# A change to a kernel

A Trainium2 kernel in Tile for eight cores. Each change is traced through the code before it is run; then its result is given, and at the end why.

## The inputs

From the reference program:

~~~python
D_MODEL = 1024
BATCH = 1
SEQ = 1024
DEPTH = 2
CTX_LEN = 256
GRID_W = 64
ROPE_BASE = 10000.0
NORM_EPS = 1e-6
NEG_INF = -1e30
A_HEADS = 8
A_KV_HEADS = 2
A_HEAD_DIM = 64
A_WIDTH = A_HEADS * A_HEAD_DIM
A_KV_WIDTH = A_KV_HEADS * A_HEAD_DIM
WINDOW = 128
A_BLOCK = 128
B_GROUPS = 8
B_WIDTH = D_MODEL // 2
B_GROUP_DIM = B_WIDTH // B_GROUPS
CHUNK = 128
EVEN_MIX = A_WIDTH + B_WIDTH
EVEN_SPLITS = [A_WIDTH, A_WIDTH + A_KV_WIDTH, A_WIDTH + 2 * A_KV_WIDTH,
               A_WIDTH + 2 * A_KV_WIDTH + B_WIDTH, A_WIDTH + 2 * A_KV_WIDTH + 2 * B_WIDTH]
EVEN_IN = A_WIDTH + 2 * A_KV_WIDTH + 2 * B_WIDTH + EVEN_MIX
C_HEADS = 16
C_NOPE = 64
C_ROPE = 32
C_V = 64
Q_RANK = 256
KV_RANK = 128
C_WIDTH = C_HEADS * C_V
ODD_SPLITS = [Q_RANK, Q_RANK + KV_RANK, Q_RANK + KV_RANK + C_ROPE]
ODD_IN = Q_RANK + KV_RANK + C_ROPE + C_WIDTH
Q_BLOCK = 128
N_EVEN = (DEPTH + 1) // 2
N_ODD = DEPTH // 2
kernel_name = 'hybrid_dit_window_gmlp_mla'
_drawn_inputs = setup_float32
def setup_float32(seed: int = 0) -> dict:
    key = jax.random.key(0)
    ks = jax.random.split(key, 24)
    f32 = jnp.float32
    def nrm(k, shape, s=1.0):
        return jax.random.normal(k, shape, f32) * s
    def w(k, shape, fan_in, g=1.0):
        return nrm(k, shape, g * fan_in ** -0.5)
    def gain(k, shape):
        return 1.0 + nrm(k, shape, 0.05)
    return {
        'x': nrm(ks[0], (BATCH, SEQ, D_MODEL)),
        'c': nrm(ks[1], (BATCH, D_MODEL)),
        'ctx': nrm(ks[2], (BATCH, CTX_LEN, D_MODEL)),
        'c_ctx': nrm(ks[3], (D_MODEL,)),
        'norm_g': gain(ks[4], (DEPTH, D_MODEL)),
        'w_ada': w(ks[5], (DEPTH, D_MODEL, 3 * D_MODEL), D_MODEL, 0.5),
        'b_ada': nrm(ks[6], (DEPTH, 3 * D_MODEL), 0.02),
        'w_in0': w(ks[7], (N_EVEN, D_MODEL, EVEN_IN), D_MODEL),
        'sink0': nrm(ks[8], (N_EVEN, A_HEADS), 0.5),
        'gm_ln_g': gain(ks[9], (N_EVEN, B_WIDTH)),
        'gm_ln_b': nrm(ks[10], (N_EVEN, B_WIDTH), 0.02),
        'gm_ws': w(ks[11], (N_EVEN, B_GROUPS, CHUNK, CHUNK), CHUNK),
        'gm_bs': 1.0 + nrm(ks[12], (N_EVEN, B_GROUPS, CHUNK), 0.02),
        'w_out0': w(ks[13], (N_EVEN, EVEN_MIX, D_MODEL), EVEN_MIX),
        'w_in1': w(ks[14], (N_ODD, D_MODEL, ODD_IN), D_MODEL),
        'q_norm': gain(ks[15], (N_ODD, Q_RANK)),
        'w_qb': w(ks[16], (N_ODD, Q_RANK, C_HEADS * (C_NOPE + C_ROPE)), Q_RANK),
        'kv_norm': gain(ks[17], (N_ODD, KV_RANK)),
        'w_kvb': w(ks[18], (N_ODD, KV_RANK, C_HEADS * (C_NOPE + C_V)), KV_RANK),
        'w_out1': w(ks[19], (N_ODD, C_WIDTH, D_MODEL), C_WIDTH),
        'final_g': gain(ks[20], (D_MODEL,)),
    }
def setup_float32(seed=0):
    import zlib
    import numpy as np
    out = dict(_drawn_inputs(seed))
    spreads = {}
    factors = {'ctx': 6.076,
     'norm_g': 4.853,
     'b_ada': 4.366,
     'sink0': 8.0,
     'gm_ln_g': 8.0,
     'gm_ln_b': 8.0,
     'gm_bs': 8.0,
     'q_norm': 8.0,
     'w_qb': 3.225,
     'kv_norm': 8.0}
    for name, (base, spread) in spreads.items():
        noise = np.random.default_rng([zlib.crc32(name.encode()), seed]).standard_normal(out[name].shape)
        drawn = base * np.exp(spread * noise) if base else spread * noise
        out[name] = __import__('jax').numpy.asarray(drawn.astype(out[name].dtype))
    for name, factor in factors.items():
        out[name] = (out[name] * factor).astype(out[name].dtype)
    return out
def setup_inputs():
    return {k: jnp.asarray(v).astype(jnp.bfloat16) for k, v in setup_float32(0).items()}
~~~

## The kernel

This version passes the check below. Parts that the changes do not touch are left out, as marked.

~~~python
from contextlib import ExitStack
import numpy as np
import ml_dtypes
from concourse import mybir
import concourse.bass as bass
F32, F16, BF = mybir.dt.float32, mybir.dt.float16, mybir.dt.bfloat16
ACTF = mybir.ActivationFunctionType
ALU = mybir.AluOpType
AX = mybir.AxisListType
G8 = [list(range(8))]
ALL = ("core_a", "core_b", "hbm")
# ... lines 12 to 21 stand in the diff
V0 R0.2 S1.0 VC0 W14 N0 QP2 M0 R1.0 MC0 QB2 W3 S1.1 GM2 QC2.1 QC2.0 T0.0 W4 R1.1 T0.1 E0.0 S1.2 QA3 E0.1 T0.2 W5 R1.2 E0.2 T0.3 S2.0 N1 QP3 E0.3 W8
GM1 M1 T0.4 MC1 R2.0 QB3 E0.4 W12 S2.1 QC3.1 QC3.0 T1.0 R2.1 T1.1 W13 E1.0 S2.2 A0 E1.1 R2.2 T1.2 W2 S3.0 E1.2 N2 B0 M2 T1.3 R3.0 MC2 GB0 T1.4 E1.3
S3.1 E1.4 W6 T2.0 R3.1 GT0 S3.2 T2.1 E2.0 A1 W11 E2.1 R3.2 T2.2 S4.0 E2.2 N3 GM0 W15 M3 T2.3 R4.0 MC3 T2.4 E2.3 S4.1 W10 E2.4 T3.0 B1 S4.2 R4.1 E3.0
T3.1 XT0 A2 XC0 E3.1 R4.2 T3.2 XG0 S5.0 E3.2 N4 B2 M4 T3.3 R5.0 C0 MC4 T3.4 E3.3 S5.1 E3.4 Y0 R5.1 S5.2 YS0 T4.0 R5.2 T4.1 E4.0 F0 S6.0 FV0 E4.1 N5
FP0 M5 T4.2 R6.0 MC5 T4.3 E4.2 S6.1 E4.3 Z0 T4.4 R6.1 T5.0 E4.4 ZG0 S6.2 E5.0 T5.1 A3 R6.2 E5.1 T5.2 B3 T5.3 E5.2 N6 A4 E5.3 M6 T5.4 B4 MC6 XT1 S7.0
XC1 E5.4 S7.1 XG1 R7.0 A5 T6.0 C1 B5 T6.1 E6.0 R7.1 XT2 Y1 XC2 E6.1 XG2 T6.2 YS1 T6.3 E6.2 C2 F1 S7.2 E6.3 FV1 T6.4 R7.2 FP1 E6.4 N7 Z1 M7 MC7 Y2 ZG1
# ... lines 28 to 34 stand in the diff
        "ctx": (None, ALL, None),
        "w_ada": (None, None, ALL),
        "b_ada": (None, ALL),
        "w_qb": (None, None, ALL),
        "w_kvb": (None, None, ALL),
    }
def _rope_tables(pos_row, pos_col, d):
    half = d // 2
    inv = 10000.0 ** (-np.arange(half // 2, dtype=np.float32) / (half // 2))
# ... lines 44 to 46 left out
    return np.cos(ang).T, np.sin(ang).T
def _rot(d):
    half = d // 2
    q = half // 2
    r = np.zeros((d, d), np.float32)
    for b in (0, half):
# ... lines 53 to 56 left out
def _tables():
# ... lines 58 to 70 left out
    sel = np.zeros((128, 2, 96), np.float16)
    for h in range(2):
        for j in range(32):
            sel[32 * h + j, h, 64 + j] = 1.0
            sel[64 + 32 * h + j, h, 64 + j] = 1.0
    for p in range(8):
# ... lines 77 to 90 left out
        mk[p, :, 256:384] = prev.T
        mk[p, :, 384:512] = nxt.T
# ... lines 93 to 95 left out
    return ii, sel, cs.astype(f), kp.astype(f), mk.astype(ml_dtypes.bfloat16), q1.astype(f)
def kernel(tc, ins, outs):
    nc = tc.nc
    V, S, P, T, D = nc.vector, nc.scalar, nc.gpsimd, nc.tensor, nc.sync
    mm = T.matmul
    act = S.activation
    tid, tsel, tcs, tkp, tmk, tq1 = (nc.inline_tensor(t, name=f"tab{i}") for i, t in enumerate(_tables()))
    x, ctx = ins["x"], ins["ctx"]
    with tc.sbuf_pool(name="sb", bufs=1) as sb, ExitStack() as es_late, ExitStack() as es_early:
# ... lines 105 to 108 left out
        def t1(shape, dt, name):
            return (sb if name in BASE else cur[0]).tile(shape, dt, name=name)
        def pt(tag, shape=(128, 512), dt=F32):
            return ps.tile(list(shape), dt, name="p_" + tag, tag=tag, bufs={"s": 3, "st": 3, "o": 2}[tag])
# ... lines 113 to 115 left out
        if True:
            pidv = V.partition_id()
            cc = t1([16, 128], BF, "cc")
            P.dma_start(out=cc[0:8, :], in_=ins["c"][0, :].rearrange("(a b) -> a b", b=128))
            P.dma_start(out=cc[8:16, :], in_=ins["c_ctx"][:].rearrange("(a b) -> a b", b=128))
            cb = t1([22, 128], BF, "cb")
            cb2 = t1([3, 128], BF, "cb2")
            tid_s = t1([128, 384], F16, "tid_s")
# ... lines 124 to 126 left out
            D.dma_start(out=xt[:], in_=x[0])
            S.dma_start(out=tid_s[:], in_=tid[:])
            D.dma_start(out=wada[0][:], in_=ins["w_ada"][0].rearrange("(k p) n -> p k n", p=128))
            S.preload_act_table_set("gelu_and_others")
            D.dma_start(out=cb[0:6, :], in_=ins["b_ada"][:, :].rearrange("l (a b) -> (l a) b", b=128))
            D.dma_start(out=cb[6:22, :], in_=ins["norm_g"][:, :].rearrange("l (a b) -> (l a) b", b=128))
            D.dma_start(out=xo[:], in_=ctx[0])
            ident, rot64, identb = tid_s[:, 0:128], tid_s[:, 128:256], tid_s[:, 256:384].bitcast(BF)
            W0 = ins["w_in0"][0].rearrange("(k p) n -> p k n", p=128)
            W = ins["w_out0"][0].rearrange("(i p) n -> p i n", p=128)
            W1 = ins["w_in1"][0].rearrange("(k p) n -> p k n", p=128)
# ... lines 138 to 142 left out
            wo0 = t1([128, 8, 1024], BF, "wo0")
            w1 = t1([128, 8, 1440], BF, "w1")
            D.dma_start(out=wkv[:], in_=W0[:, :, 512:768])
            D.dma_start(out=cb2[0:2, :], in_=ins["q_norm"][:, :].rearrange("l (a b) -> (l a) b", b=128))
            D.dma_start(out=cb2[2:3, :], in_=ins["kv_norm"][:, :])
            pid = D.partition_id()
            cs0 = t1([128, 256], F16, "cs0")
            D.dma_start(out=cs0[:], in_=tcs[bass.ds(pid, 1), :, :].rearrange("a p f -> (a p) f"))
            tmk_s = t1([128, 512], BF, "tmk_s")
            D.dma_start(out=tmk_s[:], in_=tmk[bass.ds(pid, 1), :, :].rearrange("a p f -> (a p) f"))
            held, held_b, held_c = [], [], []
            held.append(D.dma_start(out=wq[:], in_=W0[:, :, 0:512]))
            sinkB = t1([128, 8], BF, "sinkB")
            sinkC = t1([128, 2], BF, "sinkC")
            held.append(D.dma_start(out=sinkB[:], in_=ins["sink0"][0].partition_broadcast(128)))
            for i in range(4):
                held.append(D.dma_start(out=sinkC[32 * i : 32 * i + 32, :], in_=ins["sink0"][0, i::4].partition_broadcast(32)))
            lnG = t1([128, 512], BF, "lnG")
            lnB = t1([128, 512], BF, "lnB")
            held.append(D.dma_start(out=lnG[:], in_=ins["gm_ln_g"][0].partition_broadcast(128)))
            held.append(D.dma_start(out=wvv[:, 0:4, :], in_=W0[:, 0:4, 1280:1792]))
            held_b.append(D.dma_start(out=wvv[:, 4:8, :], in_=W0[:, 4:8, 1280:1792]))
            held_b.append(D.dma_start(out=wada[1][:], in_=ins["w_ada"][1].rearrange("(k p) n -> p k n", p=128)))
            held_b.append(D.dma_start(out=wu[:], in_=W0[:, :, 768:1280]))
            held_c.append(D.dma_start(out=lnB[:], in_=ins["gm_ln_b"][0].partition_broadcast(128)))
            wsn = t1([128, 8, 128], BF, "wsn")
# ... lines 169 to 177 stand in the diff
            D.dma_start(out=w1[:, :, 0:416], in_=W1[:, :, 0:416])
            D.dma_start(out=wo0[:, :, 512:1024], in_=W[:, :, 512:1024])
            tkp_s = t1([128, 128], F16, "tkp_s")
            D.dma_start(out=tkp_s[64:128, :], in_=tkp[bass.ds(pid, 1), :, :].rearrange("a p f -> (a p) f"))
            wqb = t1([128, 2, 192], BF, "wqb")
            D.dma_start(out=wqb[:], in_=ins["w_qb"][0].rearrange("(k p) n -> p k n", p=128))
            wkvb = t1([128, 256], BF, "wkvb")
            D.dma_start(out=wkvb[:], in_=ins["w_kvb"][0])
            D.dma_start(out=w1[:, :, 416:1440], in_=W1[:, :, 416:1440])
            sel = t1([128, 2, 96], F16, "sel")
            D.dma_start(out=sel[:], in_=tsel[:])
            cs1 = t1([128, 1024], F16, "cs1")
            D.dma_start(out=cs1[:], in_=tq1[:])
        def after(insts, dep, why):
            for i in insts:
                tc.add_manual_dep(i.ins, dep.ins.name, mybir.DependencyInfo(mybir.DependencyClass.Sync, mybir.DependencyReason.DATA), reason=why)
        def order(b, a):
            tc.add_manual_dep(b.ins, a.ins.name, mybir.DependencyInfo(mybir.DependencyClass.NoSync, mybir.DependencyReason.DATA), reason="order")
        half = t1([128, 8], F32, "half")
        P.memset(half[:], -0.5)
        eps_t = t1([128, 1], F32, "eps_t")
        P.memset(eps_t[:], EPS)
        ones_b = t1([128, 128], BF, "ones_b")
        P.memset(ones_b[:], 1.0)
        zw = t1([128, 512], BF, "zw")
        P.memset(zw[:], 0.0)
# ... lines 204 to 215 left out
        def warm(tile, n, rhs):
            for _ in range(n):
                mm(tile, zw[:, 0:128], rhs, start=True, stop=True)
        wt = pt("s")
        warm(wt[:], 5, zw[:])
        xts = ((xt, 128), (xo, 32))
        scr = [wk.tile([128, 1024], BF, name="scr") for _ in range(2)]
        xns = [wk.tile([128, 1024], F16, name="xn") for _ in range(2)]
        ssq = t1([128, 2], F32, "ssq")
        rsd = t1([128, 2], F32, "rsd")
        hT = t1([128, 8, 160], F16, "hT")
        xT = t1([128, 8, 160], BF, "xT")
        def x_rs(i):
            t, r = xts[i]
# ... lines 230 to 236 stand in the diff
        V.tensor_copy(cT[:], pcc[:])
        th = t1([128, 16], F32, "thc")
# ... lines 239 to 245 stand in the diff
        V.tensor_copy(cbT[:, 16:38], pcb[:, 16:38])
        M = [t1([128, 8, 6], F32, f"M{l}") for l in range(2)]
        def ada_mm(l, pm):
            for j in range(3):
                for k in range(8):
                    mm(pm[:, 2 * j : 2 * j + 2], wada[l][:, k, 128 * j : 128 * j + 128], cond[:, k : 16 : 8], start=(k == 0), stop=(k == 7))
        def ada_out(l, pm):
            m = t1([128, 6], F32, f"m{l}")
            bias = cbT[:, 16 + 3 * l : 19 + 3 * l].unsqueeze(2).to_broadcast([128, 3, 2])
            mi = V.scalar_tensor_tensor(out=m[:].rearrange("p (j s) -> p j s", s=2), in0=pm[:].rearrange("p (j s) -> p j s", s=2), scalar=0.5, in1=bias, op0=ALU.mult, op1=ALU.add)
            return m, mi
        def gather(pairs):
            with tc.collective(replica_groups=G8, shared_outs=[o for o, _ in pairs], sems=len(pairs)) as cc:
                incs = [cc.remote_dma_broadcast_einops(o, i, remote_sem=cc.sems[n], repeat="R p f -> S p R f") for n, (o, i) in enumerate(pairs)]
                trig = cc.last_trigger
                for n, (o, _) in enumerate(pairs):
                    cc.wait_inc(cc.sems[n], incs[n], acquire=[o])
            return trig
        def ada_cols(l):
            mv = M[l][:].rearrange("p r (j s) -> p (r j) s", s=2)
            A = t1([128, 8, 2], F32, f"A{l}")
            for s in range(2):
                V.scalar_tensor_tensor(out=A[:, :, s], in0=mv[:, 8:16, s], scalar=1.0, in1=cbT[:, 22 + 8 * l : 30 + 8 * l], op0=ALU.add, op1=ALU.mult)
            return A, mv[:, 0:8, :], mv[:, 16:24, :]
        pm0 = pt("o", (128, 6))
        ada_mm(0, pm0)
        m0, m0i = ada_out(0, pm0)
        gather([(M[0][:], m0[:])])
# ... lines 274 to 292 stand in the diff
        for k in range(8):
            if k in (3, 4, 5):
                act(hT[:, k, 0:128], hT[:, k, 0:128], ACTF.Identity, scale=A0[:, k, 0:1], bias=B0[:, k, 0:1])
            else:
                (P if k >= 6 else V).tensor_scalar(out=hT[:, k, 0:128], in0=hT[:, k, 0:128], scalar1=A0[:, k, 0:1], scalar2=B0[:, k, 0:1], op0=ALU.mult, op1=ALU.add)
        kvx = t1([128, 2, 160], F16, "kvx")
        kv_all = t1([128, 8, 2, 160], F16, "kv_all")
        pk0 = pt("s", (128, 160))
        for k in range(8):
            mm(pk0[:], wkv[:, k, 0:128], hT[:, k, :], start=(k == 0), stop=(k == 7))
        kraw = t1([128, 128], F16, "kraw")
        S.copy(kraw[:], pk0[:, 0:128])
        V.tensor_copy(kvx[:, 0, 128:160], pk0[:, 128:160])
        pv0 = pt("st", (128, 160))
        for k in range(8):
            mm(pv0[:], wkv[:, k, 128:256], hT[:, k, :], start=(k == 0), stop=(k == 7))
        pkr = pt("s", (128, 128))
        mm(pkr[:], rot64, kraw[:], start=True, stop=True)
        S.copy(kvx[:, 1, :], pv0[:])
        kt1 = t1([128, 128], F16, "kt1")
        kt2 = t1([128, 128], F16, "kt2")
        V.tensor_tensor(out=kt1[:], in0=kraw[:], in1=cs0[:, 0:128], op=ALU.mult)
        V.tensor_tensor(out=kt2[:], in0=pkr[:], in1=cs0[:, 128:256], op=ALU.mult)
# ... lines 316 to 322 stand in the diff
        qt1 = t1([128, 4, 128], F16, "qt1")
        qt2 = t1([128, 4, 128], F16, "qt2")
        mxs = t1([128, 8, 2], F32, "mxs")
        mxc = t1([128, 2], F32, "mxc")
        mx8 = t1([128, 8], F32, "mx8")
        nm = t1([128, 10], F16, "nm")
        es = t1([128, 10], F32, "es")
        gv = [t1([128, 512], F16, f"gv{j}") for j in range(2)]
        vvc = t1([128, 4, 32], F16, "vvc")
# ... lines 332 to 335 left out
        brs = t1([128, 2], F32, "brs")
        wsT = t1([128, 8, 128], BF, "wsT")
        wsT2 = t1([128, 8, 32], BF, "wsT2")
        cat = t1([128, 8, 160], F16, "cat")
        aR = t1([128, 8, 64], F16, "aR")
        acR = t1([128, 2, 2, 64], F16, "acR")
        den = t1([128, 10], F32, "den")
        rin = t1([128, 10], F32, "rin")
        pat = t1([128, 4, 128], F16, "pat")
# ... lines 345 to 352 stand in the diff
        def o_KS(a, d):
            for j, sl in enumerate(wins):
                for g in range(2):
                    V.tensor_copy(kW[g][rows[g], 128 * j : 128 * j + 128], kv_all[rows[g], sl, 0, 0:128].rearrange("p a f -> p (a f)"))
        def o_VS(a, d):
            for j, sl in enumerate(wins):
                V.tensor_copy(vsel[:, j, :], kv_all[:, sl, 1, 0:128].rearrange("p a f -> p (a f)"))
        def o_KC(a, d):
            for g in range(2):
                S.copy(kC[g][rows[g], :].rearrange("p (r f) -> p r f", f=32), kv_all[rows[g], :, 0, 128:160])
        def o_VC(a, d):
            S.copy(vsel[:, 2:4, :].rearrange("p a f -> p (a f)").rearrange("p (r f) -> p r f", f=32), kv_all[:, :, 1, 128:160])
        def o_Q(hf, d):
            lv["Q", hf] = pq = pt("o", (128, 2, 160))
            for i in range(2):
                for k in range(8):
                    for g in range(2):
                        c = 256 * g + 64 * (2 * hf + i)
                        mm(pq[rows[g], i, :], wq[:, k, c : c + 64], hT[:, k, :], start=(k == 0), stop=(k == 7), tile_position=(0, 64 * g), skip_group_check=True)
        def o_QS(hf, d):
            S.mul(qs[:, 2 * hf : 2 * hf + 2, :], lv["Q", hf][:], 0.125)
# ... lines 374 to 376 left out
        def o_QX(hf, d):
            h2 = slice(2 * hf, 2 * hf + 2)
            V.tensor_tensor(out=qt1[:, h2, :], in0=qs[:, h2, 0:128], in1=cs0[:, 0:128].unsqueeze(1).to_broadcast([128, 2, 128]), op=ALU.mult)
        def o_QY(hf, d):
            h2 = slice(2 * hf, 2 * hf + 2)
            V.tensor_tensor(out=qt2[:, h2, :], in0=lv["QR", hf][:], in1=cs0[:, 128:256].unsqueeze(1).to_broadcast([128, 2, 128]), op=ALU.mult)
# ... lines 383 to 386 left out
        def o_QC(hf, d):
            h2 = slice(2 * hf, 2 * hf + 2)
            for g in range(2):
                S.copy(qC[g][rows[g], h2, :], qs[rows[g], h2, 128:160])
        def o_SC(a, d):
            lv["SC"] = psc = pt("o", (128, 2, 256))
            for g in range(2):
                mm(psc[:, g, :], qC[g][:].rearrange("p i q -> p (i q)"), kC[g][:], start=True, stop=True)
        def o_RC(a, d):
            V.tensor_reduce(out=mxc[:], in_=lv["SC"][:], axis=AX.X, op=ALU.max)
        def o_S(h, d):
# ... lines 398 to 400 left out
            mm(pa[:, 0:256], identb, tmk_s[:, 0:256], start=False, stop=True, skip_group_check=True)
            mm(pa[:, 384:512], qA[g][:, i, :], kC[g][:, 0:128], start=True, stop=True, skip_group_check=True)
        def o_R(h, d):
            V.tensor_reduce(out=mxs[:, h, 0:1], in_=lv["S", h][:], axis=AX.X, op=ALU.max)
        def o_SB(g, d):
            lv["SB", g] = pb = pt("st", (128, 4, 128))
# ... lines 407 to 419 left out
        def o_NP(g, d):
            lv["NP", g] = pm_ = pt("s")
            for i in range(4):
                mm(pm_[:, 128 * i : 128 * i + 128], nm[:, 4 * g + i : 4 * g + i + 1].to_broadcast([128, 128]), ident, start=True, stop=True)
        def o_NQ(g, d):
            r = one_rows[g]
            S.copy(qA[g][r : r + 1, :, :], lv["NP", g][r : r + 1, :].rearrange("p (i q) -> p i q", i=4))
        def o_NC(g, d):
            lv["NC", g] = pt("o", (128, 128))
            mm(lv["NC", g][:], nm[:, 8 + g : 9 + g].to_broadcast([128, 128]), ident, start=True, stop=True)
# ... lines 430 to 432 left out
        def o_VT(a, d):
            if a == 0:
                lv["VT0"] = pvt = pt("st", (128, 4, 128), F16)
                for j in range(4):
                    T.transpose(pvt[:, j, :], vsel[:, j, :], ident)
            else:
                lv["VT1"] = pvo = pt("st", (128, 128), F16)
                T.transpose(pvo[:], kvx[:, 1, 0:128], ident)
        def o_VA(a, d):
            if a == 0:
                pvt = lv["VT0"]
                S.copy(vx[:, 0:2, :, 0:64], pvt[:, 0:2].rearrange("p b (g c) -> p b g c", g=2))
                S.copy(vx[:, 3:5, :, 0:64], pvt[:, 2:4].rearrange("p b (g c) -> p b g c", g=2))
            else:
                S.copy(vx[:, 2, :, 0:64], lv["VT1"][:].rearrange("p (g c) -> p g c", g=2))
        def o_VVC(a, d):
            lv["VVC"] = pvc = pt("o", (128, 4, 32))
            for j in range(4):
                for k in range(8):
                    mm(pvc[:, j, :], wvv[:, k, 128 * j : 128 * j + 128], hT[:, k, 128:160], start=(k == 0), stop=(k == 7))
        def o_GVC(a, d):
            lv["GVC"] = act(vvc[:], lv["VVC"][:], ACTF.Gelu)
        def o_AD(a, d):
            lv["AD"] = pt("o", (128, 6))
            ada_mm(1, lv["AD"])
        def o_AM(a, d):
            lv["m1"], lv["AM"] = ada_out(1, lv["AD"])
        def o_XV(a, d):
            gather([(vvc_all[:].rearrange("p r a f -> p r (a f)"), vvc[:].rearrange("p a f -> p (a f)")), (M[1][:], lv["m1"][:])])
            for i_ in ("GVC", "AM"):
                after(held_c, lv[i_], "exchange goes first")
        def o_VV(a, d):
            lv["VV"] = pvv = pt("st")
            for k in range(8):
                mm(pvv[:], hT[:, k, 0:128], wvv[:, k, :], start=(k == 0), stop=(k == 7))
        def o_GVV(a, d):
            act(gv[0][:], lv["VV"][:], ACTF.Gelu)
        def o_U(a, d):
            lv["U", a] = pu = pt("st", (128, 2, 160))
            for i in range(2):
                for k in range(8):
                    c = 128 * (2 * a + i)
                    mm(pu[:, i, :], wu[:, k, c : c + 128], hT[:, k, :], start=(k == 0), stop=(k == 7))
        def o_GU(a, d):
            act(ug[:, 2 * a : 2 * a + 2, :], lv["U", a][:], ACTF.Gelu)
        def o_PL(a, d):
            S.preload_act_table_set("exp_and_others")
        def o_ES(a, d):
            act(es[:], es[:], ACTF.Exp)
        def o_T(g, kb):
            lv["T", g, kb] = p_ = pt("st")
            k_ = kW[g][:, 128 * kb : 128 * kb + 128] if kb < 3 else kC[g][:, 128 * kb - 384 : 128 * kb - 256]
            mm(p_[:], k_, qA[g][:], start=True, stop=(kb >= 2))
            if kb < 2:
                mm(p_[:], identb, tmk_s[:, 256 + 128 * kb : 384 + 128 * kb].unsqueeze(1).to_broadcast([128, 4, 128]), start=False, stop=True)
        def o_E(g, kb):
            lv["E", g, kb] = e_ = wk.tile([128, 512], F16, name="pe0", bufs=10)
            act(e_[:], lv["T", g, kb][:], ACTF.Exp)
        def o_TC(g, d):
            lv["TC", g] = pc = pt("st", (128, 2, 128))
# ... lines 493 to 502 left out
        def o_AN(g, d):
# ... lines 504 to 506 left out
            V.tensor_tensor(out=aR[:, c, :], in0=po[:, :, 0:64], in1=rin[:, c].unsqueeze(2).to_broadcast([128, 4, 64]), op=ALU.mult)
# ... lines 508 to 517 left out
        def o_PT(a, d):
            lv["PT"] = patp = pt("s", (128, 4, 128), F16)
            for i in range(4):
                T.transpose(patp[:, i, :], aR[:, 2 * i : 2 * i + 2].rearrange("p g c -> p (g c)"), ident)
        def o_PU(a, d):
            S.copy(pat[:], lv["PT"][:])
        def o_PC(a, d):
            lv["PC"] = pacp = pt("s", (128, 4, 2, 32), F16)
            for g in range(2):
                T.transpose(pacp[:, 2 * g : 2 * g + 2].rearrange("p m d q -> p (m d q)"), acR[:, g].rearrange("p d c -> p (d c)"), ident)
        def o_PD(a, d):
            S.copy(pac[:], lv["PC"][:])
        def o_WT(a, d):
# ... lines 531 to 533 left out
            for g in range(8):
                T.transpose(pw[:, g, :], w_[:, g, :], identb[0:n, 0:n])
        def o_WU(a, d):
            (S.copy if a == 0 else V.tensor_copy)((wsT, wsT2)[a][:], lv["WT", a][:])
        def vsrc(j):
            return gv[0][:] if j == 0 else lv["PV"][:].rearrange("p a f -> p (a f)")
# ... lines 540 to 543 left out
        def o_BP(j, d):
            P.tensor_tensor(out=brs[:, j : j + 1], in0=brs[:, j : j + 1], in1=half[:, 0:1], op=ALU.pow)
# ... lines 546 to 549 left out
        def o_VX(a, d):
            V.tensor_copy(vvs[:], vvc_all[:, bass.ds((pidv // 4) * 4, 4), :, :].rearrange("p r a f -> p a r f"))
        def o_PV(a, d):
            lv["PV"] = pvs = pt("s", (128, 4, 128), F16)
            for j in range(4):
                T.transpose(pvs[:, j, :], vvs[:, j].rearrange("p r f -> p (r f)"), ident)
        def o_G(a, d):
            lv["G", a] = pg = pt("st", (128, 2, 160))
            for i in range(2):
                ch = 2 * a + i
                for k in range(8):
                    mm(pg[:, i, :], wg[:, k, 128 * ch : 128 * ch + 128], hT[:, k, :], start=(k == 0), stop=(k == 7))
# ... lines 562 to 566 left out
        def o_GM(a, d):
            c = slice(2 * a - 4, 2 * a - 2)
            V.tensor_tensor(out=ug[:, c, :], in0=ug[:, c, :], in1=sg[:, 2 * a : 2 * a + 2, :], op=ALU.mult)
        def o_Z(jp, d):
            lv["Z", jp] = pz = pt("s", (128, 2, 160))
            for jj in range(2):
                j = 2 * jp + jj
                for e in range(2):
                    r = rows[e]
# ... lines 576 to 584 stand in the diff
            V.scalar_tensor_tensor(out=cat[:, 0:4, 0:128], in0=pat[:], scalar=1.0 / 32, in1=sg[:, 0:4, 0:128], op0=ALU.mult, op1=ALU.mult)
        def o_CB(a, d):
            for e in range(2):
                V.scalar_tensor_tensor(out=cat[rows[e], 0:4, 128:160], in0=pac[rows[e], :, e, :], scalar=1.0 / 32, in1=sg[rows[e], 0:4, 128:160], op0=ALU.mult, op1=ALU.mult)
        def issue(order, table):
            for name in order.split():
                kind = name if name in table else name.rstrip("0123456789.")
                a, _, d = name[len(kind) :].partition(".")
                table[kind](int(a or 0), int(d or 0))
        issue(ORDER0, {k[2:]: f for k, f in locals().items() if k.startswith("o_")})
        pcb = pt("o", (128, 48), BF)
        T.transpose(pcb[:, 38:41], cb2[:], identb[0:3, 0:3])
        V.tensor_copy(cbT[:, 38:41], pcb[:, 38:41])
        es_early.close()
        cur[0] = es_late.enter_context(tc.sbuf_pool(name="la", bufs=1, reuse_waits="tile"))
        wk = es_late.enter_context(tc.sbuf_pool(name="wkl", bufs=2, reuse_waits="tile"))
        wo1 = t1([128, 8, 1024], BF, "wo1")
        fgC = t1([128, 256], BF, "fgC")
        late = [
            D.dma_start(out=wo1[:], in_=ins["w_out1"][0].rearrange("(k p) n -> p k n", p=128)),
        ] + [
# ... lines 606 to 623 stand in the diff
        V.tensor_copy(x1a[:, :, 128:130], B1)
        wkp = t1([128, 8, 128], BF, "wkp")
        P.memset(wkp[:, :, 0:64], 0.0)
        P.tensor_copy(wkp[:, :, 64:96], w1[:, :, 384:416])
        wr = wkp[:, :, 96:128].rearrange("p k (b s j) -> p k b s j", b=2, s=2)
        wsr = w1[:, :, 384:416].rearrange("p k (b s j) -> p k b s j", b=2, s=2)
        for b in range(2):
            P.tensor_copy(wr[:, :, b, 1, :], wsr[:, :, b, 0, :])
            P.tensor_scalar(out=wr[:, :, b, 0, :], in0=wsr[:, :, b, 1, :], scalar1=-1.0, scalar2=None, op0=ALU.mult)
# ... lines 633 to 635 left out
        P.memset(wqn[:], 0.0)
        wqs = wqb[:].rearrange("p j (h c) -> p j h c", h=2)
        wpe = t1([128, 2, 2, 2, 32], BF, "wpe")
        for h in range(2):
            P.tensor_copy(wqn[:, :, h, 0:64], wqs[:, :, h, 0:64])
            src = wqs[:, :, h, 64:96]
            P.tensor_copy(wpe[:, :, 0, h, :], src)
            dst = wpe[:, :, 1, h, :].rearrange("p j (b s i) -> p j b s i", b=2, s=2)
            srs = src.rearrange("p j (b s i) -> p j b s i", b=2, s=2)
            for b in range(2):
                P.tensor_copy(dst[:, :, b, 1, :], srs[:, :, b, 0, :])
                P.tensor_scalar(out=dst[:, :, b, 0, :], in0=srs[:, :, b, 1, :], scalar1=-1.0, scalar2=None, op0=ALU.mult)
        wk2 = t1([128, 128], BF, "wk2")
        for h in range(2):
            P.tensor_copy(wk2[:, 64 * h : 64 * h + 64], wkvb[:, 128 * h : 128 * h + 64])
        cbq = t1([128, 2], F32, "cbq")
        P.tensor_scalar(out=cbq[:], in0=cbT[:, 38:40], scalar1=float(96.0 ** -0.5), scalar2=None, op0=ALU.mult)
        for h in range(2):
            P.memset(KT[h][96:97], 1.0)
        cat1 = t1([128, 8, 128], F16, "cat1")
        fold = t1([128, 128], F32, "fold")
        for n in range(4):
            P.tensor_copy(fold[:, 32 * n : 32 * n + 32], ident[:, 0:32])
            for m in range(1, 4):
                P.tensor_tensor(out=fold[:, 32 * n : 32 * n + 32], in0=fold[:, 32 * n : 32 * n + 32], in1=ident[:, 32 * m : 32 * m + 32], op=ALU.add)
        P.tensor_scalar(out=fold[:], in0=fold[:], scalar1=1.0 / 1024, scalar2=None, op0=ALU.mult)
        v1 = t1([128, 10, 2, 65], F16, "v1")
        P.memset(v1[:, :, :, 64:65], 1.0)
# ... lines 664 to 666 left out
        qan = [t1([128, 2, n], F16, f"qan{i}") for i, n in enumerate((PR, 128 - PR))]
        qan_all = [t1([128, 8, 2, n], F16, f"qan_all{i}") for i, n in enumerate((PR, 128 - PR))]
# ... lines 669 to 690 left out
        def lat(n):
            kw = dict(start=(n == 0), stop=(n == 7))
            mm(pss[:], ones_b[:], sqs.pop(n)[:], **kw)
            mm(pkv[:], w1[:, n, 256:384], x1a[:, n, :], **kw)
            for j in range(2):
                mm(pqa[j][:], w1[:, n, 128 * j : 128 * j + 128], x1a[:, n, 0:129], **kw)
            mm(pkp[:], wkp[:, n, :], x1a[:, n, :], **kw)
        for n in range(8):
            py = pt("st", (128, 160))
            for k in range(8):
                mm(py[:], wo0[:, k, 128 * n : 128 * n + 128], cat[:, k, :], start=(k == 0), stop=(k == 7))
            V.scalar_tensor_tensor(out=x1[:, n, 0:128], in0=py[:, 0:128], scalar=g16[:, n, 0:1], in1=xT[:, n, 0:128], op0=ALU.mult, op1=ALU.add)
            V.scalar_tensor_tensor(out=x1[:, n, 130:162], in0=py[:, 128:160], scalar=g16[:, n, 1:2], in1=xT[:, n, 128:160], op0=ALU.mult, op1=ALU.add)
            sq = wk.tile([128, 162], BF, name="sq", bufs=4)
            sqs[n] = sq
            act(sq[:], x1[:, n, :], ACTF.Square)
            V.tensor_scalar(out=x1a[:, n, 130:162], in0=x1[:, n, 130:162], scalar1=A1[:, n, 1:2], scalar2=None, op0=ALU.mult)
            act(x1a[:, n, 0:128], x1[:, n, 0:128], ACTF.Copy, scale=A1[:, n, 0:1])
# ... lines 709 to 713 left out
        def gate(i0, n):
            pgs[i0] = pt("st", (128, n, 129))
            for i in range(n):
                for k in range(8):
                    mm(pgs[i0][:, i, :], w1[:, k, 416 + 128 * (i0 + i) : 544 + 128 * (i0 + i)], x1a[:, k, 0:129], start=(k == 0), stop=(k == 7))
        gsp = ((0, 3), (3, 2), (5, 3))
        gate(0, 3)
        act(rs1[:], pss[:], ACTF.Ln, scale=1.0 / 1024, bias=eps_t[:])
# ... lines 722 to 727 left out
        V.tensor_tensor(out=kvr[:], in0=pkv[:], in1=rs1h[:], op=ALU.mult)
        V.tensor_scalar(out=kvb[:, 0:128], in0=kvr[:, 0:128], scalar1=bl[:, 0:1], scalar2=None, op0=ALU.add)
        V.tensor_scalar(out=kvb[:, 128:160], in0=kvr[:, 130:162], scalar1=bl[:, 1:2], scalar2=None, op0=ALU.add)
        act(sqk[:], kvb[:], ACTF.Square)
        psk = pt("st", (128, 160))
        mm(psk[:], ones_b[:], sqk[:], start=True, stop=True)
# ... lines 734 to 738 left out
        act(rk[:], psk[:], ACTF.Ln, scale=1.0 / 128, bias=eps_t[:])
# ... lines 740 to 742 left out
        for j in range(2):
            mm(psq[:], ones_b[:], sqq[:, j, :], start=(j == 0), stop=(j == 1))
        gate(5, 3)
        V.tensor_tensor(out=kpr[64:128, :], in0=pkp[64:128, :], in1=rs1h[64:128, :], op=ALU.mult)
        V.tensor_scalar(out=kpr[64:128, 0:128], in0=kpr[64:128, 0:128], scalar1=bl[64:128, 2:3], scalar2=None, op0=ALU.add)
        V.scalar_tensor_tensor(out=kvn[:], in0=kvb[:], scalar=cbT[:, 40:41], in1=rk[:], op0=ALU.mult, op1=ALU.mult)
        V.tensor_tensor(out=kp1[64:96, :], in0=kpr[64:96, 0:128], in1=tkp_s[64:96, :], op=ALU.mult)
        V.tensor_tensor(out=kp2[64:96, :], in0=kpr[96:128, 0:128], in1=tkp_s[96:128, :], op=ALU.mult)
        V.tensor_tensor(out=kpe[64:96, 0:128], in0=kp1[64:96, :], in1=kp2[64:96, :], op=ALU.add)
        V.tensor_scalar(out=kpe[64:96, 128:160], in0=kpr[64:96, 130:162], scalar1=bl[64:96, 3:4], scalar2=None, op0=ALU.add)
        act(rq[:], psq[:], ACTF.Ln, scale=1.0 / 256, bias=eps_t[:])
        act(rq[:], rq[:], ACTF.Exp, scale=-0.5)
        for i, sl in enumerate((slice(0, PR), slice(PR, 128))):
            for j in range(2):
                V.scalar_tensor_tensor(out=qan[i][:, j, :], in0=qr[:, j, sl], scalar=cbq[:, j : j + 1], in1=rq[:, sl], op0=ALU.mult, op1=ALU.mult)
        S.preload_act_table_set("exp_and_others")
        with tc.collective(replica_groups=G8, shared_outs=[kvn_all[:], KT[0][:], KT[1][:], qan_all[0][:], qan_all[1][:]], sems=3) as cc:
            inc = cc.remote_dma_broadcast_einops(kvn_all[:], kvn[:], remote_sem=cc.sems[0], repeat="R p f -> S p R f")
            for h in range(2):
                inc += cc.remote_dma_broadcast_einops(KT[h][64:96], kpe[64:96, :], remote_sem=cc.sems[0], repeat="R p f -> S p R f")
            incq = [cc.remote_dma_broadcast_einops(qan_all[i][:], qan[i][:], remote_sem=cc.sems[1 + i], repeat="R p a f -> S p R a f") for i in range(2)]
            cc.wait_inc(cc.sems[0], inc, acquire=[kvn_all[:], KT[0][64:96], KT[1][64:96]])
            for i in range(2):
                cc.wait_inc(cc.sems[1 + i], incq[i], acquire=[qan_all[i][:]])
        for i0, n in gsp:
            V.tensor_tensor(out=g1[:, i0 : i0 + n, :], in0=pgs[i0][:], in1=rs1h[:, 0:129].unsqueeze(1).to_broadcast([128, n, 129]), op=ALU.mult)
        es_ps.close()
        ps2 = es_late.enter_context(tc.psum_pool(name="ps2", bufs=2, reuse_waits="tile"))
        def p2(tag, shape, dt=F32):
            return ps2.tile(list(shape), dt, name="p2_" + tag, tag=tag, bufs={"s": 2, "st": 2, "o": 2}[tag])
        kf = kvn_all[:].rearrange("p r f -> p (r f)")
        KTf = [KT[h][:].rearrange("p r f -> p (r f)") for h in range(2)]
        wv = wkvb[:].rearrange("p (h s c) -> p h s c", h=2, s=2)[:, :, 1, :]
# ... lines 776 to 781 left out
        def alloc(key, tag, shape, dt=F32):
            live[key] = p2(tag, shape, dt)
            p_ = live[key]
            if key in FILL:
                flat = p_[:] if len(shape) == 2 else p_[:].rearrange("p a b -> p (a b)")
                n = min(512, flat.shape[-1])
                for _ in range(FILL[key]):
                    mm(flat[:, 0:n], zw[:, 0 : shape[0]], zw[:, 0:n], start=True, stop=True)
# ... lines 790 to 794 left out
        def k_b(a, d):
            mm(alloc("KB", "st", (128, 256))[:], wk2[:], kf[:, 1024:1280], start=True, stop=True)
# ... lines 797 to 800 left out
        def v_mm(i, d):
            nb = 4 if i < 2 else 2
            p_ = alloc(f"V{i}", "st", (128, nb, 128))
# ... lines 804 to 806 left out
        def v_copy(i, d):
            p_ = live.pop(f"V{i}")
            nb = p_.shape[1]
            S.copy(v1[:, 4 * i : 4 * i + nb, :, 0:64], p_[:].rearrange("p b (h c) -> p b h c", h=2))
# ... lines 811 to 814 left out
        def q_p(t, d):
            live[f"prod{t}"] = wk.tile([128, 256], F16, name="prod")
            V.tensor_tensor(out=live[f"prod{t}"][:], in0=live.pop(f"QA{t}")[:], in1=cs1[:, 256 * t : 256 * t + 256], op=ALU.mult)
        def q_b(t, d):
            p_ = alloc(f"QB{t}", "o", (96, 2, 256))
            pr = live.pop(f"prod{t}")
            for h in range(2):
                for j in range(2):
                    mm(p_[:, h, :], wqn[:, j, h], qcols(t, j), start=(j == 0), stop=False)
                mm(p_[:, h, :], sel[:, h], pr[:], start=False, stop=True)
        def q_copy(t, h):
            S.copy(QT[h][0:96, 256 * t : 256 * t + 256], live[f"QB{t}"][:, h, :])
        def g_b(i, d):
            i0, n = gsp[i]
            g_ = g1[:, i0 : i0 + n, :]
            P.tensor_tensor(out=g_[:, :, 0:128], in0=g_[:, :, 0:128], in1=g_[:, :, 128:129].to_broadcast([128, n, 128]), op=ALU.add)
# ... lines 831 to 836 left out
        def w_g(i, d):
            k, n = i // 2, 512 * (i % 2)
            P.tensor_tensor(out=w1g[:, k, n : n + 512], in0=wo1[:, k, n : n + 512], in1=gB[:, n : n + 512], op=ALU.mult)
# ... lines 840 to 862 left out
        def m_mm(u, d):
            nm1 = live.pop(f"nm{u}")
            for b in range(2):
                mm(live[f"S{u}.2"][:, 512 + 128 * b : 640 + 128 * b], nm1[:, b : b + 1].to_broadcast([128, 128]), ident, start=True, stop=True)
        def m_copy(u, d):
            S.copy(QT[u % 2][96:97, qsl(u)], live.pop(f"S{u}.2")[96:97, 512:768])
        def t_mm(u, i):
            h = u % 2
            p_ = alloc(f"T{u}.{i}", "st", (128, 2, 256))
# ... lines 872 to 874 left out
        def e_xp(u, i):
            e_ = wk.tile([128, 2, 256], F16, name="pe1", bufs=15)
            act(e_[:], live.pop(f"T{u}.{i}")[:], ACTF.Exp)
# ... lines 878 to 885 left out
        def a_norm(u, d):
# ... lines 887 to 889 left out
            V.tensor_tensor(out=o16[u // 2][:, :, u % 2, :], in0=po[:, :, 0:64], in1=ri[:].unsqueeze(2).to_broadcast([128, 2, 64]), op=ALU.mult)
        def x_t(t, d):
            p_ = alloc(f"XT{t}", "o", (128, 2, 128), F16)
            for b in range(2):
                T.transpose(p_[:, b, :], o16[t][:, b].rearrange("p h c -> p (h c)"), ident)
        def x_c(t, d):
            live[f"oT{t}"] = t1([128, 256], F16, f"oT{t}")
            S.copy(live[f"oT{t}"][:], live.pop(f"XT{t}")[:].rearrange("p a b -> p (a b)"))
        def x_g(t, d):
            oA = t1([128, 8, PR], F16, f"oA{t}")
            with tc.collective(replica_groups=G8, shared_outs=[oA[:]], sems=1) as cc:
                i_ = cc.remote_dma_broadcast_einops(oA[:], live[f"oT{t}"][:], remote_sem=cc.sems[0], rearrange="R p (S f) -> S p R f", sizes={"S": 8})
                cc.wait_inc(cc.sems[0], i_, acquire=[oA[:]])
            live[f"oA{t}"] = oA
        def c_mul(t, d):
            a = PR * t
            (V if t == NP - 1 else P).tensor_tensor(out=cat1[:, :, a : a + PR], in0=live.pop(f"oA{t}")[:], in1=sg1[:, :, a : a + PR], op=ALU.mult)
        def y_mm(t, d):
            a = PR * t
            py = alloc(f"Y{t}", "o", (128, 256))
            for c in range(2):
                for n in range(4):
                    mm(py[32 * n : 32 * n + 32, 128 * c : 128 * c + 128], x1[:, 2 * n + c, a : a + 32], ident, start=(c == 0), stop=False, tile_position=(0, 32 * n), skip_group_check=True)
# ... lines 913 to 923 left out
        def f_p(t, d):
            P.tensor_tensor(out=live[f"sf{t}"][:, 1:2], in0=live[f"sf{t}"][:, 1:2], in1=half[:, 0:1], op=ALU.pow)
# ... lines 926 to 928 left out
        def z_g(t, d):
            a = PR * t
            oall = t1([128, 8, 256], BF, f"oall{t}")
            with tc.collective(replica_groups=G8, shared_outs=[oall[:]], sems=1) as cc:
                i_ = cc.remote_dma_broadcast_einops(oall[:], live[f"outr{t}"][:], remote_sem=cc.sems[0], repeat="R p f -> S p R f")
                cc.wait_inc(cc.sems[0], i_, acquire=[oall[:]])
            for n in range(4):
                (D if n % 2 or t < NP - 1 else S).dma_start(out=outv[a : a + 32, :, 256 * n : 256 * n + 256], in_=oall[32 * n : 32 * n + 32])
        ops = {
            "KA": k_a, "KB": k_b, "V": v_mm, "VC": v_copy, "QA": q_a, "QP": q_p, "QB": q_b, "QC": q_copy,
            "GB": g_b, "GT": g_t, "GM": g_m, "W": w_g, "S": s_mm, "R": s_max, "N": n_max, "M": m_mm, "MC": m_copy,
            "T": t_mm, "E": e_xp, "A": a_v, "B": a_norm, "XT": x_t, "XC": x_c, "XG": x_g, "C": c_mul,
# ... lines 941 to 948 left out
~~~

## The check

Each version is built for the chip and then run in the instruction-level simulator with its race detector on. The run must end, and the outputs must be finite and agree with the reference within bounds. A version can fail by a data race, a semaphore race, a deadlock, NaN or inf, wrong values, a read of memory that it has not written, or a refusal by the build. The simulator fills memory that was never written with NaN and refuses most reads of bytes that still belong to an earlier tile. Tile gives a tile its slot at its first write; tiles of one tag take their slots in the order in which the code first writes them, while other ready work may be reordered; a deadlock over slots is found when the kernel is built. The race detector takes semaphore waits and drains, with what follows from them, as order. Queue order serves between TensorE's matmuls and transposes, except in the row-tile case below; on another engine it does not order a compute instruction's write after an earlier compute instruction's read, whatever the distance. It also counts as data races, when nothing orders them, two engines on one PSUM bank and 32-partition quadrant, reads included; two matmuls from different row tiles of one tiling mode into one bank and quadrant; and two Pool instructions in which different Q7 cores both read or both write the same 16 partitions, the cores being counted from each operand's start partition. A wait on an engine's compute instruction covers its earlier compute instructions. Most reads of SBUF or PSUM bytes last written under another tensor's name are refused, padding included.

## Change 1, to the kernel above

~~~diff
--- before.py
+++ after.py
@@ -12,10 +12,10 @@
 EPS = 1e-6
 NP, PR = 4, 32
 ORDER0 = """
-KO Q0 VT1 Q1 QS0 VA1 QC0 QX0 KC KS QR0 QS1 QY0 VC VS QR1 QC1 QX1 QA0 VT0 SC QY1 VA0 S0 QA1 S1 R0 S2 RC SB1 S5 R2 SB0 VVC RB1 R1 VV GVC R5 RB0 S4 GVV
-S6 R4 S3 BN0 AD R3 S7 BP0 U0 AM R7 XV R6 U1 GU0 NM VX NP0 GU1 PV NQ0 NC0 NC1 NP1 PL BN1 T0.0 T0.1 ND0 ND1 BP1 NQ1 TC0 E0.0 BA0 WT1 WT0 EC0 E0.1 T0.2
-ES BA1 E0.2 TC1 T0.3 EC1 T0.4 E0.3 WU1 T1.0 E0.4 AC0 T1.1 E1.0 AO0 G0 WU0 E1.1 T1.2 GT0 AV0 E1.2 GS0 T1.3 AN0 AC1 T1.4 E1.3 G3 AO1 E1.4 G2 GT3 GS3 GM3
-G1 GT2 GS2 GM2 AV1 GT1 PC GS1 Z0 PD AN1 Z1 CB PT ZC0 PU ZC1 CA
+KO Q0 XT1 Q1 QS0 XC1 QX0 QC0 KC VS KS QR0 XT0 QS1 VC QY0 VT1 QR1 QC1 QX1 VT0 QA0 XC0 SC QY1 S4 RC VA0 S0 QA1 VA1 S1 R4 SB0 SB1 R1 VVC R0 RB0 S6 GVC S3
+RB1 S7 R6 AD R7 S2 AM VV R3 XV R2 MA S5 VX GVV U0 R5 BN0 U1 GU0 NM BP0 BA0 NP0 GU1 WT1 NQ0 NC1 NP1 PL T0.0 WU1 ND1 PV TC1 WT0 BN1 NQ1 E0.0 T0.1 EC1
+BP1 PG0 ES E0.1 G1 BA1 PH0 WU0 T0.2 G0 GT1 E0.2 GS1 AC1 T0.3 GT0 AO1 G3 E0.3 GS0 T0.4 GT3 NC0 T1.0 E0.4 ND0 GS3 Z1 E1.0 GM3 T1.1 ZC1 TC0 T1.2 E1.1 AV0
+E1.2 T1.3 EC0 AN0 PG1 E1.3 T1.4 G2 PH1 E1.4 AC0 AV1 GT2 AO0 PN GS2 Z0 AN1 PC GM2 PT PD ZC0 PU CB CA
 """
 ORDER = """
 W7 KB QA0 K0c K1c KA QP0 W9 QB0 K0a K1b K0b V1 GB2 QC0.0 QA1 K1a S0.0 QP1 QC0.1 GB1 GT2 S0.1 R0.0 VC1 QB1 W0 GT1 R0.1 S0.2 QC1.1 V2 W1 QC1.0 QA2 VC2
@@ -28,7 +28,7 @@
 T7.0 YS2 T7.1 E7.0 F2 E7.1 FV2 T7.2 E7.2 T7.3 FP2 E7.3 T7.4 Z2 E7.4 A6 ZG2 A7 B6 B7 XT3 XC3 XG3 C3 Y3 YS3 F3 FV3 FP3 Z3 ZG3
 """
 FILL = {'Y3': 8}
-BASE = set("cc cb cb2 tid_s sel zw tmk_s wo0 w1 wqb wkvb cs1 tkp_s half eps_t ones_b cbT cond xT cat x1 th thc wada1 M0 M1 A0 m0 m1".split())
+BASE = set("A1 g1h gB g16 cc cb cb2 tid_s sel zw tmk_s wo0 w1 wqb wkvb cs1 tkp_s half eps_t ones_b cbT cond xT cat x1 th thc wada1 M0 M1 A0 m0 m1".split())
 def input_shard_spec():
     return {
         "x": (None, ALL, None),
@@ -169,9 +169,10 @@
             held_c.append(D.dma_start(out=wsn[:], in_=ins["gm_ws"][0].rearrange("g p q -> p g q")))
             wsc = t1([32, 8, 128], BF, "wsc")
             held_c.append(D.dma_start(out=wsc[:], in_=ins["gm_ws"][0, :, bass.ds((pid % 4) * 32, 32), :].rearrange("g p q -> p g q")))
-            bs1 = t1([1, 8, 160], BF, "bs1")
-            held_c.append(D.dma_start(out=bs1[:, :, 0:128], in_=ins["gm_bs"][0].partition_broadcast(1)))
-            held_c.append(D.dma_start(out=bs1[:, :, 128:160], in_=ins["gm_bs"][0, :, bass.ds((pid % 4) * 32, 32)].partition_broadcast(1)))
+            bs1 = t1([128, 8, 160], BF, "bs1")
+            P.memset(bs1[:], 0.0)
+            held_c.append(D.dma_start(out=bs1[0:1, :, 0:128], in_=ins["gm_bs"][0].partition_broadcast(1)))
+            held_c.append(D.dma_start(out=bs1[0:1, :, 128:160], in_=ins["gm_bs"][0, :, bass.ds((pid % 4) * 32, 32)].partition_broadcast(1)))
             held_c.append(D.dma_start(out=wg[:, :, 0:512], in_=W0[:, :, 1792:2304]))
             held_c.append(D.dma_start(out=wg[:, :, 512:1024], in_=W0[:, :, 2304:2816]))
             D.dma_start(out=wo0[:, :, 0:512], in_=W[:, :, 0:512])
@@ -230,7 +231,15 @@
             V.tensor_scalar(out=ssq[0:r, i : i + 1], in0=ssq[0:r, i : i + 1], scalar1=1.0 / 1024, scalar2=EPS, op0=ALU.mult, op1=ALU.add)
             P.tensor_tensor(out=rsd[0:r, i : i + 1], in0=ssq[0:r, i : i + 1], in1=half[0:r, 0:1], op=ALU.pow)
             V.tensor_scalar_mul(xns[i][0:r, :], t[0:r, :], rsd[0:r, i : i + 1])
+        def x_tr(i):
+            r = xts[i][1]
+            px = pt("st", (128, 8, r), F16)
+            for k in range(8):
+                T.transpose(px[:, k, :], xns[i][0:r, 128 * k : 128 * k + 128], ident[0:r, 0:r])
+            V.tensor_copy(hT[:, :, 128 * i : 128 * i + r], px[:])
         act(scr[0][:], xt[:], ACTF.Square, accum_out=ssq[:, 0:1])
+        x_rs(0)
+        x_tr(0)
         pcc = pt("o", (128, 16), BF)
         T.transpose(pcc[:], cc[:], identb[0:16, 0:16])
         cT = t1([128, 16], F32, "cT")
@@ -239,7 +248,6 @@
         act(th[:], cT[:], ACTF.Tanh, scale=0.5)
         cond = t1([128, 16], F16, "cond")
         V.scalar_tensor_tensor(out=cond[:], in0=th[:], scalar=1.0, in1=cT[:], op0=ALU.add, op1=ALU.mult)
-        x_rs(0)
         pcb = pt("o", (128, 48), BF)
         T.transpose(pcb[:, 16:38], cb[0:22, :], identb[0:22, 0:22])
         cbT = t1([128, 48], F32, "cbT")
@@ -274,19 +282,11 @@
         after(held, m0i, "exchange goes first")
         act(scr[1][0:32, :], xo[:], ACTF.Square, accum_out=ssq[0:32, 1:2])
         x_rs(1)
-        for i, (t, r) in enumerate(xts):
-            px = pt("st", (128, 8, r), F16)
-            for k in range(8):
-                T.transpose(px[:, k, :], xns[i][0:r, 128 * k : 128 * k + 128], ident[0:r, 0:r])
-            V.tensor_copy(hT[:, :, 128 * i : 128 * i + r], px[:])
-        for i, (t, r) in enumerate(xts):
-            pr = pt("s", (128, 8, r), BF)
-            for k in range(8):
-                T.transpose(pr[:, k, :], t[0:r, 128 * k : 128 * k + 128], identb[0:r, 0:r])
-            if i == 0:
-                S.copy(xT[:, :, 0:128], pr[:])
-            else:
-                prc = pr
+        wt = pt("s")
+        warm(wt[:], 3, zw[:])
+        x_tr(1)
+        wt = pt("s")
+        warm(wt[:], 3, zw[:])
         A0, B0, G0 = ada_cols(0)
         V.tensor_tensor(out=hT[:, :, 128:160], in0=hT[:, :, 128:160], in1=A0[:, :, 1:2].to_broadcast([128, 8, 32]), op=ALU.mult)
         V.tensor_tensor(out=hT[:, :, 128:160], in0=hT[:, :, 128:160], in1=B0[:, :, 1:2].to_broadcast([128, 8, 32]), op=ALU.add)
@@ -316,7 +316,6 @@
         kvi = V.tensor_tensor(out=kvx[:, 0, 0:128], in0=kt1[:], in1=kt2[:], op=ALU.add)
         gather([(kv_all[:].rearrange("p r a f -> p r (a f)"), kvx[:].rearrange("p a f -> p (a f)"))])
         after(held_b, kvi, "exchange goes first")
-        S.copy(xT[:, :, 128:160], prc[:])
         lv = {}
         vsel = t1([128, 4, 128], F16, "vsel")
         qs = t1([128, 4, 160], F16, "qs")
@@ -345,8 +344,30 @@
         pac = t1([128, 4, 2, 32], F16, "pac")
         vvs = t1([128, 4, 4, 32], F16, "vvs")
         sg = t1([128, 8, 160], F16, "sg")
+        g1h = t1([128, 8], F16, "g1h")
+        gB = t1([128, 1024], F16, "gB")
+        g16 = t1([128, 8, 2], F32, "g16")
         rows = (slice(0, 64), slice(64, 128))
         wins = [bass.ds((pidv + 7) % 8, 1), bass.ds((pidv + 1) % 8, 1)]
+        def o_XT(i, d):
+            t, r = xts[i]
+            lv["XT", i] = pr = pt("s", (128, 8, r), BF)
+            for k in range(8):
+                T.transpose(pr[:, k, :], t[0:r, 128 * k : 128 * k + 128], identb[0:r, 0:r])
+        def o_XC(i, d):
+            S.copy(xT[:, :, 128 * i : 128 * i + xts[i][1]], lv["XT", i][:])
+        def o_MA(a, d):
+            lv["A1"], lv["B1"], lv["G1"] = ada_cols(1)
+            V.tensor_copy(g1h[:], lv["G1"][:, :, 0])
+            V.tensor_scalar_mul(g16[:], G0, 16.0)
+        def o_PG(a, d):
+            lv["PG", a] = pgb = pt("o")
+            for n in range(4):
+                mm(pgb[:, 128 * n : 128 * n + 128], g1h[:, 4 * a + n : 4 * a + n + 1].to_broadcast([128, 128]), ident, start=True, stop=True)
+        def o_PH(a, d):
+            S.mul(gB[:, 512 * a : 512 * a + 512], lv["PG", a][:], 0.5)
+        def o_PN(a, d):
+            S.preload_act_table_set("natural_log_exp_and_others")
         def o_KO(a, d):
             for g in range(2):
                 S.copy(kW[g][rows[g], 256:384], kvx[rows[g], 0, 0:128])
@@ -576,9 +597,9 @@
                     ch = slice(128 * j + 64 * e, 128 * j + 64 * e + 64)
                     kw = dict(tile_position=(0, 64 * e), skip_group_check=True)
                     mm(pz[r, jj, 0:128], gv[0][:, ch], wsT[:, 2 * j + e, :], start=True, stop=False, **kw)
-                    mm(pz[r, jj, 0:128], ones_b[0:1, 0:64], bs1[0:1, 2 * j + e, 0:128], start=False, stop=True, **kw)
+                    mm(pz[r, jj, 0:128], ones_b[:, 0:64], bs1[:, 2 * j + e, 0:128], start=False, stop=True, **kw)
                     mm(pz[r, jj, 128:160], gv[1][:, ch], wsT2[:, 2 * j + e, :], start=True, stop=False, **kw)
-                    mm(pz[r, jj, 128:160], ones_b[0:1, 0:64], bs1[0:1, 2 * j + e, 128:160], start=False, stop=True, **kw)
+                    mm(pz[r, jj, 128:160], ones_b[:, 0:64], bs1[:, 2 * j + e, 128:160], start=False, stop=True, **kw)
         def o_ZC(jp, d):
             V.scalar_tensor_tensor(out=cat[:, 4 + 2 * jp : 6 + 2 * jp, :], in0=lv["Z", jp][:], scalar=1.0 / 32, in1=ug[:, 2 * jp : 2 * jp + 2, :], op0=ALU.mult, op1=ALU.mult)
         def o_CA(a, d):
@@ -606,18 +627,7 @@
             D.dma_start(out=fgC[32 * n : 32 * n + 32, :], in_=ins["final_g"][256 * n : 256 * n + 256].partition_broadcast(32))
             for n in range(4)
         ]
-        A1, B1, G1 = ada_cols(1)
-        g1h = t1([128, 8], F16, "g1h")
-        V.tensor_copy(g1h[:], G1[:, :, 0])
-        gB = t1([128, 1024], F16, "gB")
-        for n0 in (0, 4):
-            pgb = pt("o")
-            for n in range(4):
-                mm(pgb[:, 128 * n : 128 * n + 128], g1h[:, n0 + n : n0 + n + 1].to_broadcast([128, 128]), ident, start=True, stop=True)
-            S.mul(gB[:, 128 * n0 : 128 * n0 + 512], pgb[:], 0.5)
-        pre = S.preload_act_table_set("natural_log_exp_and_others")
-        g16 = t1([128, 8, 2], F32, "g16")
-        V.tensor_scalar_mul(g16[:], G0, 16.0)
+        A1, B1 = lv["A1"], lv["B1"]
         x1 = t1([128, 8, 162], F16, "x1")
         x1a = t1([128, 8, 162], F16, "x1a")
         P.memset(x1[:, :, 128:130], 1.0)
~~~

### Trace

1. Hunks in diff order.
- ORDER0: new issue order, with new ops XT, XC, MA, PG, PH, PN.
- BASE: A1, g1h, gB, g16 move to pool `sb`.
- bs1: [1,8,160] becomes [128,8,160], zeroed by `P.memset(bs1[:], 0.0)`; DMAs fill row 0.
- `x_tr`: transposes of `xns[i]` into tag "st"; `x_rs(0)` and `x_tr(0)` move ahead of `pcc`.
- After the first gather: two 3-matmul warm tiles (tag "s") and `x_tr(1)`; the xT transposes leave, as does the late `S.copy(xT[:, :, 128:160], prc[:])`.
- New o_ functions; g1h, gB, g16 are declared before the ops.
- o_Z: bias matmuls contract 128 rows instead of 1.
- Late part: the A1/gB/preload/g16 block is replaced by `A1, B1 = lv["A1"], lv["B1"]`.

2. bs1. Are rows 1..127 defined when `ones_b[:, 0:64]` contracts all 128? The memset covers them with 0. The row-0 DMAs cover 0:128 and 128:160. Both overlap the memset's bytes under the same name, so Tile makes them wait. The sum is 1·bs1[0] plus 127 zeros, the same value. K becomes 128, like the neighbouring `gv[0][:, ch]` matmul, so both use one row tile; outputs stay at 64e with the same tile_position. The per-partition size is 8·160·2 = 2560 B either way, because fewer partitions still reserve the bytes on all.

3. The held_c DMAs now wait on the memset and on GVC and AM. Can that loop back? The memset has no inputs. GVC needs VVC, which needs wvv, held only by m0i and kvi. AM needs AD, which needs wada[1], in held_b. Neither reads a held_c tile, so there is no cycle.

4. `x_tr(0)` early. It reads `xns[0]`, written by `x_rs(0)` from ssq[:,0] (the Square just before) and half (memset above). ident comes from the tid_s DMA. It depends on nothing from cc or cb, so PE waiting there cannot hold up its own producer. hT[:, :, 0:128] is written once by V before the A0/B0 scaling. `x_tr(1)` fills 128:160 after `x_rs(1)` and before the A0/B0 scaling. F16 [128,8,128] is 2048 B, one bank, and the transposes write the input dtype.

5. Warm tiles. They read zw, which is memset, and nobody reads them. They take "s" slots in turn; pk0 and pkr follow. They are released on their own matmuls, so nothing is left waiting.

6. xT. Is every column written before the late read `xT[:, n, 0:128]` and `xT[:, n, 128:160]`? XC0 copies 0:128 and XC1 copies 128:160, each after its XT. Both appear in ORDER0. pr is BF, as are xt, xo (fed through identb) and xT. XT1 has K=32, but its bank holds only that tile.

7. Does any new-order op run ahead of its input? VS and VC precede VT0. KC, QC0 and QC1 precede SC. S4 precedes QA1, which is a suspicion: S reads `qA[g][:, i, :]`, and lines 398 to 400 are left out. The query columns `256 * g + 64 * (2 * hf + i)` and nm's `4 * g + i` give h = 4g+i, so h=4 is g=1, i=0, which belongs to half 0, done by QA0. S0 precedes QA1 too and is also of half 0; S1 and the rest, and both SB, follow QA1. The R ops (4,1,0,6,7,3,2,5), RB0, RB1 and RC all precede NM. NQ0 and NQ1 come after every S and SB, so the max row cannot enter the scores.

8. Second half of the order. NQ0 precedes T0.0 and NQ1 precedes T1.0. NC1, ND1, TC1, EC1, AC1, AO1 stand in that order; so do NC0, ND0, TC0, EC0, AC0, AO0. ES follows PL and precedes AC1. WU1, WU0, BA0 and BA1 precede Z1. PV precedes BN1. GS3, GM3, ZC1 and GS2, GM2, ZC0 are in order, so ug is gated before use. AN0, AN1 precede PT; both AO precede PC; PD precedes CB and PU precedes CA.

9. Tag "s", 3 slots; QR and S have their tags in hidden lines and are taken as "s" for the hardest case: XT1, QR0, XT0, QR1, S4, S0, S1, S6, S3, S7, S2, S5, NP0, NP1, PV, Z1, Z0, PC, PT. QR1 needs XC1; S4 needs QY0; S0 needs XC0; S1 needs QY1; S6 needs R4; S3 needs R1; S7 needs R0; S2 needs R6; S5 needs R7; PT needs ZC1. Every release is issued earlier in the text, so this tag has no cycle.

10. Tag "st", 3 slots: VT1, VT0, SB0, SB1, VV, U0, U1, perhaps WT1, T0.0, TC1, perhaps WT0, T0.1, G1, T0.2, G0, T0.3, G3, T0.4, T1.0, T1.1, TC0, T1.2, T1.3, T1.4, G2. SB1 needs VA0 (issued just before S0). T0.2 needs WU0 or EC1; T0.3 needs GS1 or E0.2; T0.4 needs GS0 or E0.3; T1.1 needs GS3 or E0.4; T1.4 needs E1.2; G2 needs EC0. All are earlier.

11. Tag "o", 2 slots, with WT taken here instead of in "st": Q0, Q1, SC (QS0), VVC (QS1), AD (RC), WT1 (GVC), NC1 (AM), WT0 (WU1), PG0 (ND1). With AC and AV assumed here too: AC1 (PH0), NC0 (WU0), AV0 (AO1), PG1 (ND0), AC0 (AN0), AV1 (PH1). Each named release stands earlier. pe0 has 10 buffers; ten E tiles fit, and two more for EC would find AV0 and AC1 already issued.

12. o_MA. It reads M[1] and follows XV, whose gather carries `acquire=[o]` for M[1]. cbT 30:38 lies in the early 16:38 copy. A1, M1, g1h, gB, g16 live in `sb`, so closing es_early leaves them valid for the late reads. PG reads g1h after MA; PH0 and PH1 fill gB 0:512 and 512:1024. `0.5` and `16.0` are unchanged. `lv["G1"]` and `lv["G", 1]` are different keys.

13. PN loads the natural-log set after the last GT and E ops in issue order; the later PD and PU are copies, which the Trainium skill says every set contains. Only a table load moves.

14. The names `pre` and `G1` vanish; no printed line reads them, though some later lines are left out. Space: `sb` grows by about 2.2 KiB while the early pool is open, and the early total cannot be formed from the printed lines.

15. Weighing: no certain fault. The riskiest new access is S4 reading qA before QA1, closed by the h = 4g+i layout in `nm[:, 4 * g + i ...]`; next is the slot order, which closes at every release. Remaining doubt lies in early space and hidden tags. The forecast is a pass.

Verdict before the run: it passes the check (chance of passing: 84 in 100).

### Result

The version passed the check.

## Why change 1 passed

A near version deadlocked:

~~~text
concourse.bass_interp.DeadlockException: Deadlock detected!
Core 0, ins I-1018, BassTilePoolBoundary (release boundary of pool ea) from kernel.py::619 deadlocked waiting for instruction I-1202, InstTensorScalarPtr from kernel.py::717 to complete in instruction I-1018
Core 0, ins I-1018, BassTilePoolBoundary (release boundary of pool ea) from kernel.py::619 deadlocked waiting for instruction I-1183, InstActivation from kernel.py::718 to complete in instruction I-1018
Core 0, ins I-1018, BassTilePoolBoundary (release boundary of pool ea) from kernel.py::619 deadlocked waiting for instruction I-1133, InstActivation from kernel.py::718 to complete in instruction I-1018
[cut]
~~~

From that version to this one:

~~~diff
--- before.py
+++ after.py
@@ -29,5 +29,5 @@
 """
 FILL = {'Y3': 8}
-BASE = set("g1h gB g16 cc cb cb2 tid_s sel zw tmk_s wo0 w1 wqb wkvb cs1 tkp_s half eps_t ones_b cbT cond xT cat x1 th thc wada1 M0 M1 A0 m0 m1".split())
+BASE = set("A1 g1h gB g16 cc cb cb2 tid_s sel zw tmk_s wo0 w1 wqb wkvb cs1 tkp_s half eps_t ones_b cbT cond xT cat x1 th thc wada1 M0 M1 A0 m0 m1".split())
 def input_shard_spec():
     return {
~~~

The easiest place to break was the lifetime of `A1`. The change moves `ada_cols(1)` from after `es_early.close()` into `o_MA`, which is issued while `cur[0]` is still the early pool. `t1` uses `sb` only for names in `BASE`. The late loop still reads `A1` in `V.tensor_scalar(... scalar1=A1[:, n, 1:2] ...)` and `act(x1a[:, n, 0:128], ..., scale=A1[:, n, 0:1])`.

The near version lacked only `A1` in `BASE`, so the tile went into the early pool. Its message shows I-1018, the release boundary of pool ea, waiting for I-1202 (InstTensorScalarPtr) and for I-1183 and I-1133 (InstActivation). Counting lines, 619 is `es_early.close()`, and 717 and 718 are those two readers. The way back is likely, since the message prints only the boundary's waits: both instructions write `x1a`, a tile of the late pool, and with `reuse_waits="tile"` a tile of that pool must wait for the users of early tiles on its own bytes. With `A1` in `sb`, the boundary has no late reader to wait for.

`B1` is a view of `M[1]`, and `M1` was already in `BASE`. In the kernel before the change `ada_cols(1)` ran after `cur[0]` became the late pool, which protected `A1`.

The rule, from code and message: a pool's release waits for every reader of its tiles.

On a chip. No chip run of this version is shown, and a pass in the simulator leaves that open.

The trace in hindsight. Step 12 decided it: "A1, M1, g1h, gB, g16 live in `sb`, so closing es_early leaves them valid for the late reads". It names the right tile. The near run adds that the penalty would be a deadlock at the pool boundary rather than stale bytes.

Step 3 is loose, since of the held_c DMAs only the two that write `bs1` depend on its memset. Recounted: the 2560 B of `bs1`, the one-bank `x_tr` tile and h = 4g+i. Step 15 ranked S4 before QA1 as riskiest, which is not where the near version broke.

Steps 9 to 11 assumed the tags of QR, S, WT, AC and AV, and the EC buffers, whose lines are left out. The pass settles the open doubts on slots and early space.

To carry over. When a computation moves from after a pool's close to before it, check for each tile it allocates which pool now holds it and whether any instruction that writes a tile of the successor pool still reads it.
